# A change to a kernel

A Trainium2 kernel in Tile. Each change is traced through the code before it is run; then its result is given, and at the end why.

## The inputs

From the reference program:

~~~python
D_MODEL = 2048
BATCH = 1
SEQ = 256
DEPTH = 1
HEAD_DIM = 128
GDN_HEADS = 8
MOBA_HEADS = 8
GDN_WIDTH = GDN_HEADS * HEAD_DIM
MOBA_WIDTH = MOBA_HEADS * HEAD_DIM
MIX_WIDTH = GDN_WIDTH + MOBA_WIDTH
CONV_WIDTH = 4
GDN_CHUNK = 64
MOBA_BLOCK = 256
MOBA_TOPK = 3
MOBA_Q_CHUNK = 32
N_GROUPS = 4
EXPERTS_PER_GROUP = 8
N_EXPERTS = N_GROUPS * EXPERTS_PER_GROUP
TOPK_IN_GROUP = 2
D_EXPERT = 512
EXPERT_ROW_BLOCK = 128
RMS_EPS = 1e-6
NEG_INF = -1e30
IN_SPLITS = (GDN_WIDTH, GDN_WIDTH, GDN_WIDTH, GDN_WIDTH, GDN_HEADS, GDN_HEADS, MOBA_WIDTH, MOBA_WIDTH, MOBA_WIDTH)
IN_PROJ_WIDTH = 4 * GDN_WIDTH + 2 * GDN_HEADS + 3 * MOBA_WIDTH
kernel_name = 'hybrid_gdn_moba_hier_moe_block'
_drawn_inputs = setup_inputs
def setup_inputs(seed: int = 0) -> dict:
    key = jax.random.key(seed)
    ks = jax.random.split(key, 20)
    f32 = jnp.float32
    def nrm(k, shape, scale):
        return jax.random.normal(k, shape, f32) * scale
    x = nrm(ks[0], (BATCH, SEQ, D_MODEL), 1.0)
    norm_mix_w = 1.0 + nrm(ks[1], (DEPTH, D_MODEL), 0.02)
    w_in = nrm(ks[2], (DEPTH, D_MODEL, IN_PROJ_WIDTH), D_MODEL ** -0.5)
    gdn_conv_w = nrm(ks[3], (DEPTH, CONV_WIDTH, 3 * GDN_WIDTH), CONV_WIDTH ** -0.5)
    gdn_A_log = jnp.log(jax.random.uniform(ks[4], (DEPTH, GDN_HEADS), f32, 1.0, 16.0))
    dt = jnp.exp(jax.random.uniform(ks[5], (DEPTH, GDN_HEADS), f32, float(np.log(1e-3)), float(np.log(1e-1))))
    gdn_dt_bias = dt + jnp.log(-jnp.expm1(-dt))
    gdn_out_norm_w = 1.0 + nrm(ks[6], (DEPTH, HEAD_DIM), 0.02)
    moba_out_norm_w = 1.0 + nrm(ks[7], (DEPTH, HEAD_DIM), 0.02)
    w_out = nrm(ks[8], (DEPTH, MIX_WIDTH, D_MODEL), MIX_WIDTH ** -0.5)
    norm_ffn_w = 1.0 + nrm(ks[9], (DEPTH, D_MODEL), 0.02)
    w_router_group = nrm(ks[10], (DEPTH, D_MODEL, N_GROUPS), D_MODEL ** -0.5)
    b_router_group = nrm(ks[11], (DEPTH, N_GROUPS), 0.01)
    w_router_expert = nrm(ks[12], (DEPTH, D_MODEL, N_EXPERTS), D_MODEL ** -0.5)
    b_router_expert = nrm(ks[13], (DEPTH, N_EXPERTS), 0.01)
    w_expert_gate = nrm(ks[14], (DEPTH, N_EXPERTS, D_MODEL, D_EXPERT), D_MODEL ** -0.5)
    w_expert_up = nrm(ks[15], (DEPTH, N_EXPERTS, D_MODEL, D_EXPERT), D_MODEL ** -0.5)
    w_expert_down = nrm(ks[16], (DEPTH, N_EXPERTS, D_EXPERT, D_MODEL), D_EXPERT ** -0.5)
    norm_final_w = 1.0 + nrm(ks[17], (D_MODEL,), 0.02)
    return {'x': x, 'norm_mix_w': norm_mix_w, 'w_in': w_in, 'gdn_conv_w': gdn_conv_w,
            'gdn_A_log': gdn_A_log, 'gdn_dt_bias': gdn_dt_bias, 'gdn_out_norm_w': gdn_out_norm_w,
            'moba_out_norm_w': moba_out_norm_w, 'w_out': w_out, 'norm_ffn_w': norm_ffn_w,
            'w_router_group': w_router_group, 'b_router_group': b_router_group,
            'w_router_expert': w_router_expert, 'b_router_expert': b_router_expert,
            'w_expert_gate': w_expert_gate, 'w_expert_up': w_expert_up,
            'w_expert_down': w_expert_down, 'norm_final_w': norm_final_w}
def setup_inputs(seed=0):
    import zlib
    import numpy as np
    out = dict(_drawn_inputs(seed))
    spreads = {}
    factors = {'gdn_out_norm_w': 3.711,
     'b_router_group': 23.316,
     'norm_final_w': 7.977,
     'moba_out_norm_w': 3.942,
     'norm_ffn_w': 2.849,
     'b_router_expert': 8.0}
    for name, (base, spread) in spreads.items():
        noise = np.random.default_rng([zlib.crc32(name.encode()), seed]).standard_normal(out[name].shape)
        drawn = base * np.exp(spread * noise) if base else spread * noise
        out[name] = jnp.asarray(drawn.astype(out[name].dtype))
    for name, factor in factors.items():
        out[name] = (out[name] * factor).astype(out[name].dtype)
    return out
~~~

## The kernel

This version passes the check below. Parts that the changes do not touch are left out, as marked.

~~~python
import itertools
from contextlib import ExitStack
import concourse.bass as bass
import concourse.tile as tile
from concourse import mybir
from concourse._compat import with_exitstack
F32 = mybir.dt.float32
F32R = mybir.dt.float32r
BF = mybir.dt.bfloat16
I32 = mybir.dt.int32
AF = mybir.ActivationFunctionType
OP = mybir.AluOpType
AX = mybir.AxisListType
PSUM = bass.MemoryType.PSUM
DRAM = bass.MemoryType.DRAM
D = 2048
T = 256
HD = 128
NK = D // 128
NE = 32
EB, NATB = 8, 3
FE = 512
SL = 64
EPS = 1e-6
BIG = 1e30
NX, NA = 2, 5
FIRST = "x" * NX + "a" * NA + "mrm"
ROUND = "x" * NX + "a" * NA + "mm"
NQ = NE // 4
PFI, PF0 = 3, 1
XA, XB = 2, 4
WARM = (10, 2, 2)
HT = 4
LASTS = ((0, 0, 512), (1, 0, 512), (0, 512, 512), (1, 512, 512), (0, 1024, 512), (1, 1024, 512), (0, 1536, 512),
         (1, 1536, 256), (1, 1792, 256))
BS = 128 * 128 + 128
def bcast_rows(ap, offset, n, parts=128):
    return bass.AP(tensor=ap.tensor, offset=ap.offset + offset, ap=[[0, parts], [1, n]])
@with_exitstack
def tile_block(ctx, tc, x, norm_mix_w, w_in, conv_w, A_log, dt_bias, gonw, monw, w_out, nfw,
               w_rg, b_rg, w_re, b_re, w_g, w_u, w_d, nfinal, out, dbg=None):
    nc = tc.nc
    def dump(name, ap):
        if dbg is not None and name in dbg:
            nc.sync.dma_start(dbg[name], ap)
    pool = ctx.enter_context
    cst = pool(tc.tile_pool(name="cst", bufs=1))
    xp = pool(tc.tile_pool(name="xp", bufs=1))
    pp = pool(tc.tile_pool(name="pp", bufs=1, space=PSUM))
    drp = pool(tc.tile_pool(name="drp", bufs=1, space=DRAM))
    wxm = pool(tc.tile_pool(name="wxm", bufs=1, reuse_waits="tile"))
    rawp = pool(tc.tile_pool(name="rawp", bufs=1, reuse_waits="tile"))
    lstk = ExitStack()
    late = lstk.enter_context(tc.tile_pool(name="late", bufs=1))
    ring = lstk.enter_context(tc.tile_pool(name="ring", bufs=1))
    xtp = pool(tc.tile_pool(name="xtp", bufs=1, side="right", reuse_waits="tile"))
    pre = ExitStack()
    prc = pre.enter_context(tc.tile_pool(name="prc", bufs=1, side="right"))
    order = ExitStack()
    order.enter_context(tc.manual_schedule())
    def ps_proj(name):
        return pp.tile([128, 512], F32, name=name, tag="pj", bufs=4)
    def ps_tmp(name):
        return pp.tile([128, 512], F32, name=name, tag="pt", bufs=4)
    xs = xp.tile([128, 2, D], F32, name="xs")
    xv = x.rearrange("o (b p) d -> (o p) b d", p=128)
    def load_x(c0, n):
        for b in range(2):
            nc.sync.dma_start(xs[:, b, c0:c0 + n], xv[:, b, c0:c0 + n])
    rn = xp.tile([16, 128], F32, name="rn")
    nc.sync.dma_start(rn, norm_mix_w.rearrange("o (c p) -> (o c) p", p=128))
    load_x(0, 512)
    di = prc.tile([128, 128], I32, name="di")
    nc.gpsimd.iota(di, pattern=[[1, 128]], base=0, channel_multiplier=-1)
    ident = cst.tile([128, 128], F32, name="ident")
    nc.vector.tensor_scalar(ident, di, 0.0, None, op0=OP.is_equal)
    mhalf = cst.tile([128, 16], F32, name="mhalf")
    nc.vector.memset(mhalf, -0.5)
    ones1 = prc.tile([128, 1], F32, name="ones1")
# ... lines 80 to 82 left out
    nfe = cst.tile([128, 16], F32, name="nfe")
    colw = prc.tile([128, 114], F32, name="colw")
    nfr = prc.tile([128, 16], F32, name="nfr")
# ... lines 86 to 89 left out
    xhl = [[xtp.tile([128, NK // 2, T], F32R, name="xt" + c, tag="xw", bufs=2 * NX) for _ in range(2)] for c in "hl"]
    xh, xl = ([t[k // 8][:, k % 8] for k in range(NK)] for t in xhl)
    work = pre.enter_context(tc.tile_pool(name="work", bufs=1, side="right"))
    def wt(name, shape, tag=None, bufs=2, dt=F32):
        return work.tile(shape, dt, name=name, tag=tag or name, bufs=bufs)
    r0 = wt("r0", [128, 128], "E", EB)
    nc.gpsimd.dma_start(r0[0:96], conv_w.rearrange("o t (c p) -> (o t c) p", p=128))
    nc.gpsimd.dma_start(r0[96:97], gonw)
    nc.gpsimd.dma_start(r0[97:98], monw)
    r1 = wt("r1", [16, 128], "E", EB)
    nc.gpsimd.dma_start(r1, nfw.rearrange("o (c p) -> (o c) p", p=128))
    wba = wt("wba", [128, NK, 16], "E", EB)
    nc.gpsimd.dma_start(wba, w_in[0, :, 4096:4112].rearrange("(k p) c -> p k c", p=128))
    aexp = prc.tile([128, 8], F32, name="aexp")
    dtb = prc.tile([128, 8], F32, name="dtb")
    wr = late.tile([128, NK, 36], F32, name="wr")
    brow = cst.tile([128, 36], F32, name="brow")
    tile_of = lambda k: slice(k // 8 * 1024 + k % 8, k // 8 * 1024 + k % 8 + 1017, 8)
    def later_loads():
        nc.sync.dma_start(aexp, bcast_rows(A_log, 0, 8))
        nc.sync.dma_start(dtb, bcast_rows(dt_bias, 0, 8))
        yield
        nc.sync.dma_start(wr[:, :, 0:4], w_rg.rearrange("o (k p) n -> (o p) k n", p=128))
        yield
        nc.sync.dma_start(wr[:, :, 4:36], w_re.rearrange("o (k p) n -> (o p) k n", p=128))
        yield
        nc.sync.dma_start(nfe.rearrange("p (h k) -> p h k", k=8), nfw.rearrange("o (h p k) -> (o p) h k", p=128, k=8))
        nc.sync.dma_start(brow[:, 0:4], bcast_rows(b_rg, 0, 4))
        nc.sync.dma_start(brow[:, 4:36], bcast_rows(b_re, 0, 32))
        yield
    ss = prc.tile([128, 2, 4], F32, name="ss")
    rr = prc.tile([128, 2], F32, name="rr")
    R = prc.tile([128, T], F32, name="R")
    def norm_steps():
# ... lines 124 to 132 left out
        nc.vector.reduce_sum(rr, ss, axis=AX.X)
        nc.vector.tensor_scalar(rr, rr, 1.0 / D, EPS, op0=OP.mult, op1=OP.add)
        nc.gpsimd.tensor_tensor(rr, rr, mhalf[:, 0:2], op=OP.pow)
        yield
        dg = wt("dg", [128, 3, 128], "E", EB)
# ... lines 138 to 145 left out
    def x_step(k):
        pt = ps_tmp("px")
        for b in range(2):
            nc.tensor.transpose(pt[:, b * 128:(b + 1) * 128], xs[:, b, k * 128:(k + 1) * 128], ident)
        nc.scalar.activation(xh[k], pt[:, 0:256], AF.Copy, scale=nmc(k))
        nc.vector.scalar_tensor_tensor(xl[k], pt[:, 0:256], nmc(k), xh[k].bitcast(F32),
                                       op0=OP.mult, op1=OP.subtract)
    GK, GQ, GV, GZ, MQ, MK, MV = 1024, 0, 2048, 3072, 4112, 5136, 6160
    chunks = [("gk", 0), ("gq", 0), ("gv", 0), ("gz", 0), ("mv", 0), ("gk", 1), ("gq", 1), ("gv", 1),
              ("mk", 0), ("mq", 0), ("mk", 1), ("gz", 1), ("mq", 1), ("mv", 1),
              ("wo", 0), ("wo", 1), ("wo", 2), ("wo", 3)]
    base = {"gk": GK, "gq": GQ, "gv": GV, "gz": GZ, "mk": MK, "mq": MQ, "mv": MV, "wo": 0}
    raws, splits = {}, {}
    RAWB, SPB = 4, 6
    def load(n):
        kind, hf = chunks[n // 16]
        src = w_out if kind == "wo" else w_in
        c0, k0 = base[kind] + hf * 512, n % 16
        t = rawp.tile([128, 2, 512], F32, name="w_raw", tag="raw", bufs=RAWB)
        if n in (4, 6, 8):
            load_x(256 * n - 512, 512)
        v = src[0, k0 * 128:(k0 + 2) * 128, c0:c0 + 512].rearrange("(k p) c -> p k c", p=128)
        for i in (0, 1) if n == 0 else [slice(0, 2)]:
            nc.sync.dma_start(t[:, i], v[:, i])
        raws[n], raws[n + 1] = t[:, 0], t[:, 1]
    def split(n):
        hi = ring.tile([128, 512], F32R, name="w_hi", tag="hi", bufs=SPB)
        nc.scalar.copy(hi, raws[n])
        lo = ring.tile([128, 512], F32R, name="w_lo", tag="lo", bufs=SPB)
        nc.vector.tensor_sub(lo, raws.pop(n), hi.bitcast(F32))
        splits[n] = (hi, lo)
    NT = 16 * len(chunks)
    ahead = [0, 0]
    def stream(n):
        while ahead[0] < min(NT, n + 2 * RAWB, 2 * n + 8):
            load(ahead[0])
            ahead[0] += 2
        while ahead[1] < min(NT, n + SPB - 1, 2 * n + 1):
            split(ahead[1])
            ahead[1] += 1
    def unit_T(pb, n):
        k = n % 16
        wh, wl = splits.pop(n)
        for c in range(4):
            o, cs = quarter(pb, c), slice(c * 128, (c + 1) * 128)
            nc.tensor.matmul(o, wh[:, cs], xh[k], start=(k == 0 and c % 2 == 0), stop=False, skip_group_check=True)
            nc.tensor.matmul(o, wh[:, cs], xl[k], start=False, stop=False, skip_group_check=True)
        for c in range(4):
            o, cs = quarter(pb, c), slice(c * 128, (c + 1) * 128)
            nc.tensor.matmul(o, wl[:, cs], xh[k], start=False, stop=(k == NK - 1), skip_group_check=True)
    def unit_N(pb, n, ah, al):
        k = n % 16
        wh, wl = splits.pop(n)
        for b in range(2):
            bs = slice(b * 128, (b + 1) * 128)
            nc.tensor.matmul(pb[b], ah[:, bs], wh, start=(k == 0), stop=False)
            nc.tensor.matmul(pb[b], al[:, bs], wh, start=False, stop=False)
        for b in range(2):
            nc.tensor.matmul(pb[b], ah[:, b * 128:(b + 1) * 128], wl, start=False, stop=(k == NK - 1))
    tasks = []
    clock = [0]
    def push(gen, delay=0, tail=False):
        tasks.append([clock[0] + delay, gen, tail])
    def tick(budget=3):
        clock[0] += 1
        for t in list(tasks):
            if not budget:
                break
            if t[0] <= clock[0]:
                budget -= 1
                try:
                    t[0] = clock[0] + (next(t[1]) or GAP)
                except StopIteration:
                    tasks.remove(t)
    GAP = 2
    tri_ = wt("tri", [128, 2, 128], "E", EB)
    tri_le, tri_gt = tri_[:, 0], tri_[:, 1]
    stri_bf = cst.tile([128, 128], BF, name="stri_bf")
    ones_bf = cst.tile([128, 128], BF, name="ones_bf")
    NEGD = prc.tile([128, 384], F32, name="NEGD")
    iot = cst.tile([128, SL], F32, name="iot")
    dsc = cst.tile([128, 32], F32, name="dsc")
    idc = prc.tile([128, 8, 32], F32, name="idc")
    dY = drp.tile([1, 8 * BS], F32, name="dY")
    wbs = wt("wbs", [128, NK, 32], "E", EB, F32R)
    beta = prc.tile([128, 2, 8], F32, name="beta")
    negG = prc.tile([128, 2, 8], F32, name="negG")
    suf = prc.tile([128, 8], F32, name="suf")
    drow = drp.tile([2, 8, 2, 128], F32, name="drow")
    pba = ps_tmp("pba")
    fold = prc.tile([32, 16], F32, name="fold")
    def more_consts():
        nc.gpsimd.iota(iot, pattern=[[1, SL]], base=1, channel_multiplier=0, allow_small_or_imprecise_dtypes=True)
        nc.gpsimd.iota(dsc, pattern=[[-1, 32]], base=32, channel_multiplier=0, allow_small_or_imprecise_dtypes=True)
        nc.vector.tensor_scalar(tri_le, di, 0.0, None, op0=OP.is_ge)
        nc.vector.tensor_scalar(tri_gt, di, 0.0, None, op0=OP.is_lt)
        nc.vector.tensor_scalar(stri_bf, di, 0.0, None, op0=OP.is_gt)
        nc.vector.memset(ones_bf, 1.0)
        yield
        dd = wt("cd", [128, 384], "E", EB)
        for c, bs in ((0, 0), (1, 128), (2, 0)):
            nc.gpsimd.iota(dd[:, c * 128:(c + 1) * 128], pattern=[[-1, 128]], base=bs, channel_multiplier=1,
                           allow_small_or_imprecise_dtypes=True)
        for c, bs in ((0, 0), (1, 128), (2, 0)):
            nc.gpsimd.affine_select(out=NEGD[:, c * 128:(c + 1) * 128], in_=dd[:, c * 128:(c + 1) * 128],
                                    pattern=[[-1, 128]], compare_op=OP.is_ge, fill=BIG, base=bs, channel_multiplier=1)
        yield
        nc.vector.tensor_mul(wr, wr, nfr[:, :, None].to_broadcast([128, NK, 36]))
        yield
        zr = wt("zr", [128, 516], "E", EB)
        nc.vector.memset(zr, 0.0)
        ones = wt("o32", [128, 8, 32], "E", EB)
        nc.vector.memset(ones, 1.0)
        yield
        for i in range(2):
            nc.sync.dma_start(dY.rearrange("c f -> (c f)").rearrange("(a p f) -> p a f", p=128, f=516)[:, i], zr)
        for g in range(4):
            ps = slice(32 * g, 32 * g + 32)
            nc.gpsimd.affine_select(out=idc[ps], in_=ones[ps], pattern=[[-1, 8], [1, 32]], compare_op=OP.is_equal,
                                    fill=0.0, base=-8 * g, channel_multiplier=0)
    def ba_step(k):
        nc.tensor.matmul(pba[0:32, 0:256], wbs[:, k, :], xh[k], start=(k == 0), stop=False, skip_group_check=True)
        nc.tensor.matmul(pba[0:16, 0:256], wbs[:, k, 0:16], xl[k], start=False, stop=(k == NK - 1),
                         skip_group_check=True)
    def decay_task():
        bas = wt("bas", [32, T], "s2", 4)
        nc.scalar.copy(bas, pba[0:32, 0:256])
        nc.vector.tensor_add(fold, ident[0:32, 0:16], ident[0:32, 16:32])
        yield 2
        pz = ps_tmp("pzz")
        zz = wt("zz", [128, 2, 16], "sm", 5)
        for b in range(2):
            nc.tensor.matmul(pz[:, b * 16:(b + 1) * 16], bas[:, b * 128:(b + 1) * 128], fold, start=(b == 0), stop=True,
                             skip_group_check=True)
        for b in range(2):
            nc.vector.tensor_scalar(zz[:, b], pz[:, b * 16:(b + 1) * 16], rr[:, b:b + 1], None, op0=OP.mult)
        nc.vector.tensor_scalar(zz[:, :, 0:8], zz[:, :, 0:8], -1.0, None, op0=OP.mult)
        nc.vector.tensor_add(zz[:, :, 8:16], zz[:, :, 8:16], dtb[:, None, :].to_broadcast([128, 2, 8]))
        sa, sb, sc, sp = (wt(n, [128, 2, 16], "sm", 5) for n in ("sa", "sb", "sc", "sp"))
        nc.scalar.activation(sa, zz, AF.Abs)
        nc.scalar.activation(sa, sa, AF.Exp, scale=-1.0)
        nc.scalar.activation(aexp, aexp, AF.Exp)
        yield 2
        nc.vector.scalar_tensor_tensor(beta, zz[:, :, 0:8], 0.0, sa[:, :, 0:8], op0=OP.is_lt, op1=OP.max)
        nc.vector.tensor_scalar(sc[:, :, 0:8], sa[:, :, 0:8], 1.0, None, op0=OP.add)
        nc.vector.reciprocal(sc[:, :, 0:8], sc[:, :, 0:8])
        nc.vector.tensor_mul(beta, beta, sc[:, :, 0:8])
        yield 1
        nc.vector.tensor_scalar(sb, sa, 2.0, None, op0=OP.add)
        nc.vector.reciprocal(sb, sb)
        nc.vector.tensor_mul(sa, sa, sb)
        nc.vector.tensor_mul(sb, sa, sa)
        nc.vector.tensor_scalar(sc, sb, 1.0 / 19, None, op0=OP.mult)
        for n in (17, 15, 13, 11):
            nc.vector.scalar_tensor_tensor(sc, sc, 1.0 / n, sb, op0=OP.add, op1=OP.mult)
        yield 2
        for n in (9, 7, 5, 3):
            nc.vector.scalar_tensor_tensor(sc, sc, 1.0 / n, sb, op0=OP.add, op1=OP.mult)
        nc.vector.scalar_tensor_tensor(sc, sc, 1.0, sa, op0=OP.add, op1=OP.mult)
        nc.vector.tensor_scalar(zz, zz, 0.0, None, op0=OP.max)
        nc.vector.scalar_tensor_tensor(sp, sc, 2.0, zz, op0=OP.mult, op1=OP.add)
        gg = prc.tile([128, 2, 8], F32, name="gg")
        for b in range(2):
            nc.vector.scalar_tensor_tensor(gg[:, b], sp[:, b, 8:16], -1.0, aexp, op0=OP.mult, op1=OP.mult)
        yield 3
        pg = ps_tmp("pg")
        nc.tensor.matmul(pg[:, 0:16], tri_le, gg.rearrange("p b h -> p (b h)"), start=True, stop=True,
                         skip_group_check=True)
        nc.tensor.matmul(pg[:, 16:24], tri_gt, gg[:, 0], start=False, stop=True, skip_group_check=True)
        rows = prc.tile([128, 2, 8, 2], F32, name="rows")
        nc.vector.tensor_copy(rows[:, 1], pg[:, 0:16].rearrange("p (b h) -> p h b", b=2))
        nc.vector.tensor_sub(rows[:, 0], rows[:, 1], sp[:, :, 0:8].rearrange("p b h -> p h b"))
        nc.vector.tensor_scalar(negG, pg[:, 0:16].rearrange("p (b h) -> p b h", b=2), -1.0, None, op0=OP.mult)
        nc.vector.tensor_copy(suf, pg[:, 16:24])
        yield
        pr = ps_tmp("pr")
        nc.tensor.transpose(pr[:32, 0:128], rows.rearrange("p a h b -> p (a h b)"), ident)
        rsb = prc.tile([32, 128], F32, name="rsb")
        nc.scalar.copy(rsb, pr[:32, 0:128])
        yield
        nc.sync.dma_start(drow.rearrange("a h b t -> (a h b) t"), rsb)
        push(decay(0), 3)
    E = {}
    def decay(hf):
        heads = range(4 * hf, 4 * hf + 4)
        for H in heads:
            e = wt("E", [128, 6, 128], "E", EB)
            E[H] = e
            off = drow.offset + H * 256
            nc.sync.dma_start(e[:, 0:4].rearrange("p (a b) t -> p a (b t)", a=2),
                              bass.AP(tensor=drow.tensor, offset=off, ap=[[0, 128], [2048, 2], [1, 256]]))
            nc.sync.dma_start(e[:, 4:6],
                              bass.AP(tensor=drow.tensor, offset=off + 128, ap=[[0, 128], [2048, 2], [1, 128]]))
            yield 1
        yield 1
        for H in heads:
            e = E[H]
            for s, op in ((0, OP.is_gt), (2, OP.is_ge), (4, OP.is_gt), (5, OP.is_ge)):
                nc.gpsimd.affine_select(out=e[:, s], in_=e[:, s], pattern=[[1, 128]], compare_op=op, fill=-BIG, base=0,
                                        channel_multiplier=-1)
            yield 1
        for H in heads:
            e = E[H]
            nc.scalar.activation(e[:, 0:4:2], e[:, 0:4:2], AF.Exp, bias=negG[:, 0, H:H + 1])
            nc.scalar.activation(e[:, 1:4:2], e[:, 1:4:2], AF.Exp, bias=suf[:, H:H + 1])
            nc.scalar.activation(e[:, 4:6], e[:, 4:6], AF.Exp, bias=negG[:, 1, H:H + 1])
            if H % 2:
                yield 1
    def quarter(pb, h):
        return pb[h // 2][:, (h % 2) * 256:(h % 2) * 256 + 256]
    def conv_silu(pb, c0, dst):
        for hp in (0, 2):
            q = [quarter(pb, hp + i) for i in range(2)]
            cc = [wt("cc", [128, 2, T], "E", EB) for _ in range(2)]
            ss_, ts = [c[:, 0] for c in cc], [c[:, 1] for c in cc]
            for i in range(2):
                nc.vector.tensor_mul(ss_[i], q[i], R)
                nc.vector.scalar_tensor_tensor(ts[i], q[i], cw(3, c0 + hp + i), R, op0=OP.mult, op1=OP.mult)
            yield 2
            for tap in (2, 1, 0):
                s = 3 - tap
                for i in range(2):
                    nc.vector.scalar_tensor_tensor(ts[i][:, s:T], ss_[i][:, 0:T - s], cw(tap, c0 + hp + i), ts[i][:, s:T],
                                                   op0=OP.mult, op1=OP.add)
            yield 2
            for i in range(2):
                nc.scalar.activation(dst(hp + i), ts[i], AF.Silu)
            yield 1
    kq, bv, zs, pss, YY = {}, {}, {}, {}, {}
    def qk_task(hf, la, pb):
        c0 = base["gk"] if la == 0 else base["gq"]
        sqs = []
        def dst(h):
            if la == 0:
                kq[4 * hf + h] = wt("kq", [128, 2, T], "kq", 5)
            return kq[4 * hf + h][:, la]
        yield from conv_silu(pb, c0 // 128 + 4 * hf, dst)
        for h in range(4):
            s2 = wt("s2", [128, T], "s2", 4)
            nc.scalar.activation(s2, kq[4 * hf + h][:, la], AF.Square)
            sqs.append(s2)
            if h % 2:
                yield 2
        if la == 0:
            pss[hf] = ps_tmp("pss")
        for h in range(4):
            for b in range(2):
                c = (h * 2 + la) * 2 + b
                nc.tensor.matmul(pss[hf][:, c:c + 1], sqs[h][:, b * 128:(b + 1) * 128], ones1,
                                 start=(la == 0 and h == 0 and b == 0), stop=True, skip_group_check=True)
        if la == 0:
            return
        rk = wt("rk", [128, 4, 2, 2], "rk", 1)
        psv = pss[hf][:, 0:16].rearrange("p (h a b) -> p h a b", h=4, a=2)
        nc.vector.tensor_scalar(rk[:, :, 0], psv[:, :, 0], EPS, None, op0=OP.add)
        nc.vector.tensor_scalar(rk[:, :, 1], psv[:, :, 1], EPS, float(HD), op0=OP.add, op1=OP.mult)
        rkf = rk.rearrange("p h a b -> p (h a b)")
        nc.gpsimd.tensor_tensor(rkf, rkf, mhalf, op=OP.pow)
        yield 4
        prk = ps_tmp("prk")
        nc.tensor.transpose(prk[:16, 0:128], rkf, ident)
        rks = wt("rks", [16, 128], "rks", 1)
        nc.scalar.copy(rks, prk[:16, 0:128])
        yield
        drk = drp.tile([16, 128], F32, name=f"drk{hf}")
        nc.sync.dma_start(drk, rks)
        yield
        RN = [wt("RN", [128, 2, T], "YY", 4) for _ in range(4)]
        for h in range(4):
            nc.sync.dma_start(RN[h].rearrange("p a t -> p (a t)"), bcast_rows(drk, h * 512, 512))
        yield
        for h in range(4):
            nc.gpsimd.tensor_mul(kq[4 * hf + h], kq[4 * hf + h], RN[h])
            yield 1
        for h in range(4):
            H = 4 * hf + h
            e = E[H]
            p0 = ps_tmp("pA0")
            nc.tensor.matmul(p0, kq[H][:, 0, 0:128], kq[H].rearrange("p a t -> p (a t)"), start=True, stop=True)
            e0 = e[:, 0:4].rearrange("p s t -> p (s t)")
            nc.vector.tensor_mul(e0, p0, e0)
            p1 = ps_tmp("pA1")
            p1v = p1[:, 0:256].rearrange("p (a t) -> p a t", a=2)
            nc.tensor.matmul(p1v, kq[H][:, 0, 128:256], kq[H][:, :, 128:256], start=True, stop=True)
            nc.vector.tensor_mul(e[:, 4:6], p1v, e[:, 4:6])
            yield 1
            nc.sync.dma_start(square(dU[hf], h), e[:, 0:5:4])
        yield
        side.append(inverse(hf))
    side = []
    def side_step():
        if side:
            try:
                next(side[0])
            except StopIteration:
                side.pop(0)
    def inverse(hf):
        UB = wt("UB", [128, 32, 32], "nat", NATB)
        for g in range(4):
            nc.sync.dma_start(UB[32 * g:32 * g + 32], blocks(dU[hf], 0, 32))
        YB = wt("YB", [128, 8, 32], "YB", 1)
        nc.vector.tensor_copy(YB, idc)
        for _ in range(6):
            yield
        nc.vector.memset(UB.rearrange("p j k -> p (j k)")[:, 0:1024:33], -1.0)
        for j in range(30, -1, -1):
            n = 32 - j
            pr = wt("ybp", [128, 8, 32], "ybp", 1)[:, :, 0:n]
            nc.vector.tensor_tensor(pr, UB[:, j, None, j:32].to_broadcast([128, 8, n]), YB[:, :, j:32], op=OP.mult)
            yield
            nc.vector.tensor_reduce(YB[:, :, j:j + 1], pr, axis=AX.X, op=OP.add, negate=True)
            yield
        for g in range(4):
            nc.sync.dma_start(blocks(dY, 8 * 128 * g, 8), YB[32 * g:32 * g + 32])
        push(heads(hf), 3)
    def heads(hf):
        for h in range(4):
            y = wt("YY", [128, 2, 2, 128], "YY", 4)
            YY[4 * hf + h] = y
            nc.sync.dma_start(y[:, 1], square(dY, h))
            push(head_task(4 * hf + h), 5)
            yield 1
    dU = [drp.tile([1, 8 * BS], F32, name=f"dU{hf}") for hf in range(2)]
    def square(t, h):
        return bass.AP(tensor=t.tensor, offset=t.offset + 2 * h * BS, ap=[[128, 128], [BS, 2], [1, 128]])
    def blocks(t, off, rows):
        return bass.AP(tensor=t.tensor, offset=t.offset + off, ap=[[BS // 4, 32], [128, rows], [1, 32]])
    def v_task(hf, pb):
        vs = {}
        def dst(h):
            vs[h] = wt("vT", [128, T], "s2", 4)
            return vs[h]
        yield from conv_silu(pb, base["gv"] // 128 + 4 * hf, dst)
        yield 1
        for h in range(4):
            H = 4 * hf + h
            pv = ps_tmp("pv")
            bv[H] = wt("bv", [128, 2, 128], "bv", 5)
            for b in range(2):
                nc.tensor.transpose(pv[:, b * 128:(b + 1) * 128], vs[h][:, b * 128:(b + 1) * 128], ident)
            for b in range(2):
                nc.scalar.activation(bv[H][:, b], pv[:, b * 128:(b + 1) * 128], AF.Copy, scale=beta[:, b, H:H + 1])
            yield 1
    def z_evac(hf, pb):
        z = wt("zs", [128, 2, 512], "nat", NATB)
        for b in range(2):
            nc.scalar.activation(z[:, b], pb[b], AF.Silu, scale=rr[:, b:b + 1])
        for h in range(4):
            zs[4 * hf + h] = z[:, :, h * 128:(h + 1) * 128]
    def out_head(og, h, wcol):
        pt = ps_tmp("pto")
        for b in range(2):
            nc.tensor.transpose(pt[:, b * 128:(b + 1) * 128], og[:, b], ident)
        mh, ml = mx["h", h // 8][:, h % 8], mx["l", h // 8][:, h % 8]
        nc.scalar.activation(mh, pt[:, 0:256], AF.Copy, scale=wcol)
        nc.vector.scalar_tensor_tensor(ml, pt[:, 0:256], wcol, mh.bitcast(F32),
                                       op0=OP.mult, op1=OP.subtract)
    done = [0]
    def head_task(H):
        e, y = E[H], YY[H]
        L0, A0, L1, A1 = e[:, 0:2], e[:, 2:4], e[:, 4], e[:, 5]
        U = [L0[:, 0], L1]
        nc.vector.transpose(y[:, 0].rearrange("p b t -> p (b t)"), y[:, 1].rearrange("p b t -> p (b t)"))
        ZT = wt("ZT", [128, 2, 64], "ZT", 4)
        for n in (32, 64):
            pz = ps_tmp("pz")
            pzv = pz[:, 0:256].rearrange("p (b t) -> p b t", b=2)
            lows = [(slice(r, r + n), slice(r + n, r + 2 * n)) for r in range(0, 128, 2 * n)]
            for a, c in lows:
                for b in range(2):
                    nc.tensor.matmul(pzv[c, b, 0:n], U[b][a, c], y[a, 1, b, a], start=(b == 0), stop=True,
                                     skip_group_check=True)
            for i, (a, c) in enumerate(lows):
                if i:
                    nc.vector.tensor_copy(ZT[c, :, 0:n], pzv[c, :, 0:n])
                else:
                    nc.scalar.copy(ZT[c, :, 0:n], pzv[c, :, 0:n])
            yield
            py = ps_tmp("py")
            pyv = py[:, 0:256].rearrange("p (b t) -> p b t", b=2)
            for a, c in lows:
                for b in range(2):
                    nc.tensor.matmul(pyv[a, b, 0:n], ZT[c, b, 0:n], y[c, 0, b, c], start=(b == 0), stop=True,
                                     skip_group_check=True)
            if n == 32:
                a, c = lows[0]
                for b in range(2):
                    nc.tensor.matmul(pyv[c, b, 0:n], y[c, 0, b, c], ZT[c, b, 0:n], start=(b == 0), stop=True,
                                     skip_group_check=True)
                nc.scalar.activation(y[c, 1, :, a], pyv[c, :, 0:n], AF.Copy, scale=-1.0)
            for a, c in lows:
                nc.vector.tensor_scalar(y[a, 0, :, c], pyv[a, :, 0:n], -1.0, None, op0=OP.mult)
# ... lines 538 to 559 left out
        yield 1
        nc.vector.tensor_scalar(so, so, 1.0 / HD, EPS, op0=OP.mult, op1=OP.add)
        nc.gpsimd.tensor_tensor(so, so, mhalf[:, 0:2], op=OP.pow)
        yield 1
        for b in range(2):
# ... lines 565 to 573 left out
    def mkq_task(hf, la, pb):
        for h in range(4):
            if la == 0:
                kq[8 + 4 * hf + h] = wt("mkq", [128, 2, T], "kq", 5)
            nc.vector.tensor_mul(kq[8 + 4 * hf + h][:, la], quarter(pb, h), R)
            if h % 2:
                yield 1
        if la:
            push(att_task(hf), 1)
    def att_task(hf):
        halves = ((0, slice(0, 128)), (1, slice(128, 384)))
        mxs = {}
        for h in range(6):
            if h < 4:
                H = 4 * hf + h
# ... lines 589 to 594 left out
                nc.vector.scalar_tensor_tensor(s, NEGD, -(2.0 ** -(H + 1)) / scale, ps[:, 0:384],
                                               op0=OP.mult, op1=OP.add)
                m = wt("mx", [128, 2], "so", 6)
                for b, sl in halves:
# ... lines 599 to 601 left out
            if 1 <= h < 5:
                H = 4 * hf + h - 1
# ... lines 604 to 608 left out
            if h >= 2:
                H = 4 * hf + h - 2
# ... lines 611 to 617 left out
    def mix_done(hf):
        half[hf] += 1
        if half[hf] == 2:
            push(pv_task(hf, 2 - hf), 2 - hf)
    def mv_evac(hf, pb):
        mvv[hf] = wt("mv", [128, 2, 512], "nat", NATB)
        for b in range(2):
            nc.scalar.activation(mvv[hf][:, b], pb[b], AF.Copy, scale=rr[:, b:b + 1])
    def pv_task(hf, gap):
        pos, ogs, sos = {}, {}, {}
        for h in range(8):
            if h < 4:
                H = 4 * hf + h
                v_ = mvv[hf][:, :, h * 128:(h + 1) * 128]
                P = PT[H][:, 1]
# ... lines 633 to 645 left out
            if 1 <= h < 5:
                so = sos[h - 1]
                nc.vector.tensor_scalar(so, so, 1.0 / HD, EPS, op0=OP.mult, op1=OP.add)
                nc.gpsimd.tensor_tensor(so, so, mhalf[:, 0:2], op=OP.pow)
            if 2 <= h < 6:
                i = h - 2
# ... lines 652 to 659 left out
    def keep_warm(n):
        pw = ps_tmp("pw")
        for _ in range(n):
            nc.tensor.matmul(pw[:, 0:128], ident, ident, start=True, stop=True)
# ... lines 664 to 666 left out
    def column_steps():
        pc = ps_tmp("pc")
        nc.tensor.transpose(pc[:, 0:98], r0[:98], ident[:98, :98])
        nc.tensor.transpose(pc[:, 128:144], r1, ident[:16, :16])
        nc.vector.tensor_copy(colw[:, 0:98], pc[:, 0:98])
        nc.vector.tensor_copy(nfr, pc[:, 128:144])
        yield
        nc.scalar.copy(wbs[:, :, 0:16], wba)
        nc.vector.tensor_sub(wbs[:, :, 16:32], wba, wbs[:, :, 0:16].bitcast(F32))
        yield
    while ahead[0] < 8:
        load(ahead[0])
        ahead[0] += 2
# ... lines 680 to 687 left out
    for n in range(16 * 14):
# ... lines 689 to 708 left out
        if n == 0:
            for i in range(2):
                t = wxm.tile([128, 2, NK // 2, T], F32R, name="mhl", tag="wm", bufs=2)
# ... lines 712 to 734 left out
    r2 = cst.tile([128, 2], F32, name="r2")
    s2p = cst.tile([128, 2, 4], F32, name="s2p")
    prt = ps_tmp("prt")
    prv = prt[:, 0:72].rearrange("p (b n) -> p b n", b=2)
    def transpose_x2(k, pt):
        for b in range(2):
            nc.tensor.transpose(pt[:, b * 128:(b + 1) * 128], xs[:, b, k * 128:(k + 1) * 128], ident)
        return pt
    def route(k, xt):
        for b in range(2):
            nc.tensor.matmul(prv[:, b], xt[:, b * 128:(b + 1) * 128], wr[:, k], start=(k == 0 and b == 0),
                             stop=(k == NK - 1), skip_group_check=True)
    def last_columns(pb):
# ... lines 748 to 751 left out
        xt = {k: ring.tile([128, 512], F32, name="xt4", tag="hi", bufs=SPB)[:, 0:256] for k in range(12, 16)}
# ... lines 753 to 763 left out
    def residual(c, pb):
        n = 512
        for c0 in range(c * 512, (c + 1) * 512, n):
            for b in range(2):
                nc.vector.tensor_add(xs[:, b, c0:c0 + n], xs[:, b, c0:c0 + n], pb[b][:, c0 - c * 512:c0 - c * 512 + n])
        for b in range(2):
            nc.scalar.activation(pb[b], xs[:, b, c * 512:(c + 1) * 512], AF.Square, accum_out=s2p[:, b, c:c + 1])
    def router_task(c):
        xts = {}
        for k in range(4 * c, 4 * c + 6):
            if k < 4 * c + 4:
                pt = transpose_x2(k, ps_tmp("px2"))
                xts[k] = late.tile([128, T], F32, name="xt", bufs=3)
# ... lines 777 to 783 left out
    def kind_from(n):
        return itertools.islice(itertools.chain(FIRST, itertools.cycle(ROUND)), n, None)
    wx, ready, used = {"x": []}, [], [0]
    def raw_tiles(n):
        return [rawp.tile([128, 2, 512], F32, name="acc", tag="raw", bufs=RAWB) for _ in range(n)]
    def next_kind():
        used[0] += 1
        return next(kind_from(used[0] - 1))
    def wslot(kind):
        if kind == "r":
            return raw_tiles(4)
        if kind == "x":
            if len(wx["x"]) < 2 * NX:
                ts = [xtp.tile([128, 2048], F32, name="wx", tag="xw", bufs=2 * NX) for _ in range(2)]
# ... lines 798 to 800 left out
        elif kind == "a":
            ts = [wx["a"].tile([128, 4096], F32, name="we", tag="we", bufs=NA)]
        else:
            ts = [wxm.tile([128, 4096], F32, name="wm", tag="wm", bufs=2)]
        return [t.rearrange("p (k c) -> p k c", c=512) for t in ts]
    def fetch(srcs):
# ... lines 807 to 813 left out
        for i, (_, j, t, v) in enumerate(sorted(steps, key=lambda s: s[:2])):
            if i:
                yield ks[j]
            nc.sync.dma_start(t, v)
        yield [[ts[i * len(ts) // 8][:, i % (8 // len(ts))] for i in range(8)] for ts in (a, b)]
    def quad_loads(g):
# ... lines 820 to 825 left out
        if g == NQ - 1:
            rooms = {}
            for pr, c0, n in LASTS:
# ... lines 829 to 833 left out
                for j, ts in enumerate(rooms[pr]):
# ... lines 835 to 837 left out
                    for i, v in enumerate(vs):
                        src = w_d[0, es[2 * pr + j], i * m * 128:(i + 1) * m * 128, c0:c0 + n]
                        nc.sync.dma_start(v, src.rearrange("(f p) c -> p f c", p=128))
                    out.append([vs[f // m][:, f % m] for f in range(4)])
                yield out
# ... lines 843 to 850 left out
    def load_step():
        if asked[0] is None:
            gen[0] += 1
            gen[1] = quad_loads(gen[0])
            next(gen[1])
        t = next(gen[1])
        while t is not None and not isinstance(t, str):
            ready.append(t)
            t = next(gen[1], None)
        asked[0] = t
    def weights():
        while not ready:
            load_step()
        return ready.pop(0)
    due = 0
    for n in range(16 * 14, NT):
# ... lines 867 to 872 left out
        if n % 16 == 15:
# ... lines 874 to 876 left out
            else:
                while tasks:
                    tick(8)
                last_columns(pb)
        if "a" not in wx and all(t[2] for t in tasks):
            pre.close()
            wx["a"] = pool(tc.tile_pool(name="wxa", bufs=1, side="right", reuse_waits="tile"))
# ... lines 884 to 890 left out
    ep = pool(tc.tile_pool(name="ep", bufs=1, reuse_waits="tile"))
    st = lambda n, shape, dt=F32: ep.tile(shape, dt, name=n)
    def one_hots(g):
        oh = ep.tile([128, 2, 4, SL], F32R, name="oh", bufs=1)
        for b in range(2):
            nc.vector.tensor_tensor(oh[:, b], iot[:, None, :].to_broadcast([128, 4, SL]),
                                    slot[:, b, 4 * g:4 * g + 4, None].to_broadcast([128, 4, SL]), op=OP.is_equal)
        return oh
    def pieces(name, shape):
        return [ep.tile(shape, F32R, name=name + c, tag="part" + c, bufs=2) for c in "hl"]
    def parts(half, h, engine=nc.vector):
        src = xs[:, :, half * 1024:(half + 1) * 1024].rearrange("p b (i k) -> p b k i", k=8)[:, :, 2 * h:2 * h + 2]
        hi, lo = pieces("x", [128, 2, 2, 128])
        nc.scalar.copy(hi, src)
        engine.tensor_sub(lo, src, hi.bitcast(F32))
        return hi, lo
    def to_hidden(ph, k0):
        hT = ep.tile([128, 2, 4 * SL], F32, name="hT", bufs=HT)
        nc.vector.tensor_tensor(hT, ph.rearrange("p (k s) -> p k s", k=2),
                                nfe[:, k0:k0 + 2, None].to_broadcast([128, 2, 4 * SL]), op=OP.mult)
        return hT
    def gather(oh, half, h, xp=None):
        ph = ps_tmp("ph")
        hi, lo = xp or parts(half, h)
        for w in (hi, lo):
            for b in range(2):
                for i in range(2):
                    nc.tensor.matmul(ph[:, i * 256:(i + 1) * 256], w[:, b, i],
                                     oh[:, b].rearrange("p e s -> p (e s)"), start=(w is hi and i + b == 0),
                                     stop=(w is lo and b == 1), skip_group_check=True)
        return to_hidden(ph, 8 * half + 2 * h)
    def hidden(pgu, half, hT, h, pr, ws):
        for i in range(2):
            kk = 2 * h + i
            for j in range(2):
                c0 = (2 * pr + j) * SL
                nc.tensor.matmul(pgu[j * SL:(j + 1) * SL], hT[:, i, c0:c0 + SL], ws[j][kk],
                                 start=(half + kk == 0), stop=(half == 1 and kk == 7))
    def banks():
        return [[ps_proj("pgate"), ps_proj("pup")] for _ in range(2)]
    def first_part():
        oh, pgu = one_hots(0), banks()
        ws = weights()
        hTs = [gather(oh, 0, h, first_parts[h]) for h in range(2)]
        for h in range(4):
            hidden(pgu[0][0], 0, hTs[h], h, 0, ws)
            if h < 2:
                hTs.append(gather(oh, 0, h + 2))
        return oh, hTs, pgu
    while 2 * len(ready) < len(FIRST):
        load_step()
    nc.vector.reduce_sum(r2, s2p, axis=AX.X)
    nc.vector.tensor_scalar(r2, r2, 1.0 / D, EPS, op0=OP.mult, op1=OP.add)
    nc.gpsimd.tensor_tensor(r2, r2, mhalf[:, 0:2], op=OP.pow)
    first_parts = [parts(0, h, nc.gpsimd) for h in range(2)]
    lg = st("lg", [128, 2, 36])
    for b in range(2):
        nc.vector.scalar_tensor_tensor(lg[:, b], prv[:, b], r2[:, b:b + 1], brow, op0=OP.mult, op1=OP.add)
    dump("lg", lg)
    keep_warm(WARM[0])
# ... lines 951 to 968 left out
    for _ in first_max(el, E8, m1, o1, eone):
        next(groups, None)
    nc.vector.scalar_tensor_tensor(em, o1, -BIG, el, op0=OP.mult, op1=OP.add)
    ogb = ogr[:, :, :, None].to_broadcast(E8)
    Mi = [st(f"M{i}", [128, 2, 32], BF) for i in range(2)]
    Mb = st("Mb", [128, 2, 32], BF)
    pq, pn = ps_tmp("pq"), ps_tmp("pn")
    def count(i, o):
        M = Mi[i]
        nc.vector.tensor_mul(M.rearrange("p b (g e) -> p b g e", e=8), o, ogb)
        nc.tensor.matmul(pq[:, 0:32], stri_bf, M[:, 0], start=(i == 0), stop=(i == 1), skip_group_check=True)
        nc.tensor.matmul(pq[:, 32:64], ones_bf, M[:, 0], start=False, stop=False, skip_group_check=True)
        nc.tensor.matmul(pq[:, 32:64], stri_bf, M[:, 1], start=False, stop=(i == 1), skip_group_check=True)
        for b in range(2):
            nc.tensor.matmul(pn[:, 0:32], ones_bf, M[:, b], start=(i == 0 and b == 0), stop=(i == 1 and b == 1))
# ... lines 984 to 993 left out
    nc.vector.scalar_tensor_tensor(slot, pq[:, 0:64].rearrange("p (b e) -> p b e", b=2), 1.0, Mb,
                                   op0=OP.add, op1=OP.mult)
    start = [first_part()]
    t4, ptg, w1, w2 = st("t4", G4), st("ptg", G1), st("w1", E1), st("w2", E1)
    GMr = st("GMr", [128, 2, 33])
    GM = GMr[:, :, 0:32]
# ... lines 1000 to 1007 left out
    nc.vector.reciprocal(ptg, ptg)
    nc.vector.tensor_scalar(w1, w2, 1.0, None, op0=OP.add)
    nc.vector.reciprocal(w1, w1)
    nc.vector.tensor_mul(w1v, w1v, ogr)
# ... lines 1012 to 1016 left out
    key = st("key", [128, 32])
    nc.vector.scalar_tensor_tensor(key, pn[:, 0:32], float(SL), dsc, op0=OP.is_gt, op1=OP.mult)
    k8 = st("k8", [128, 8])
    nc.vector.max(k8, key)
    nov = st("nov", [128, 1])
    nc.vector.tensor_scalar(k8, k8, 0.0, None, op0=OP.is_gt)
    nc.vector.reduce_sum(nov, k8, axis=AX.X)
    novi = st("novi", [1, 1], I32)
    nc.vector.tensor_copy(novi, nov[0:1])
    nc.scalar.activation(t4, t4, AF.Silu)
    GO = st("GO", [128, 2, 32])
    nc.vector.scalar_tensor_tensor(GO, slot, SL + 0.5, GM, op0=OP.is_gt, op1=OP.mult)
    dump("GM", GM)
    dump("slot", slot)
    order.close()
    pool(tc.manual_schedule(engines={mybir.EngineType.SP}))
    def overflow(n, noh):
        room = [wslot(next_kind())[0][:, 0:4] for _ in range(2)]
        with tc.For_i(0, n, 1):
            nc.vector.tensor_copy(noh, noh)
            cur = ep.tile([128, 1], F32, name="ov_cur")
            nc.vector.reduce_max(cur, key, axis=AX.X)
            oh = ep.tile([128, 32], F32, name="ov_oh")
            nc.vector.tensor_scalar(oh, key, cur, None, op0=OP.is_equal)
            go = ep.tile([128, 2], F32, name="ov_go")
            gs = ep.tile([128, 2, 32], F32, name="ov_gs")
# ... lines 1043 to 1046 left out
            ei = ep.tile([1, 1], I32, name="ov_ei")
            nc.vector.tensor_scalar(ei, cur[0:1], -1.0, 32.0, op0=OP.mult, op1=OP.add)
            e = nc.sync.value_load(ei, min_val=0, max_val=NE - 1)
            pgu = [[ps_proj(f"ovg{b}"), ps_proj(f"ovu{b}")] for b in range(2)]
            for q in range(4):
                r0 = q // 2 * 1024
                for i, w in enumerate((w_g, w_u)):
                    nc.sync.dma_start(room[i], w[0, bass.ds(e, 1), r0:r0 + 1024, :]
                                      .rearrange("o (p k) c -> (o p) k c", k=8)[:, q % 2 * 4:q % 2 * 4 + 4])
                for h in range(2):
# ... lines 1057 to 1069 left out
            for b in range(2):
                hg = ep.tile([128, 512], F32, name="hg")
# ... lines 1072 to 1076 left out
                hgT.append(ep.tile([128, 4, 128], F32, name="hgT", bufs=2))
                nc.scalar.copy(hgT[b].rearrange("p f s -> p (f s)"), pht)
            for c in range(4):
                wt = room[c % 2]
                nc.sync.dma_start(wt, w_d[0, bass.ds(e, 1), :, c * 512:(c + 1) * 512]
                                  .rearrange("o (f p) c -> (o p) f c", p=128))
                for b in range(2):
# ... lines 1084 to 1086 left out
                    nc.vector.scalar_tensor_tensor(acc(b, c * 512), py, go[:, b:b + 1], acc(b, c * 512),
                                                   op0=OP.mult, op1=OP.add)
    def acc(b, c0, n=512):
        return wx["acc"][2 * b + c0 // 1024][:, c0 // 512 % 2, c0 % 512:c0 % 512 + n]
    def quad(g, last):
# ... lines 1092 to 1094 left out
        for half in range(2):
# ... lines 1096 to 1106 left out
            if half == 0:
                for pr in range(2):
# ... lines 1109 to 1115 left out
                    GT.append(ep.tile([128, 2, 128], F32R, name="GT", bufs=2))
                    nc.scalar.copy(GT[pr].rearrange("p b t -> p (b t)"), pgt[:, 0:256])
                    sl.append(ep.tile([128, 2], F32, name="sl", bufs=4))
# ... lines 1119 to 1124 left out
        for pr in range(2):
            hg = ep.tile([128, 512], F32, name="hg")
# ... lines 1127 to 1133 left out
            hgT.append(ep.tile([128, 4, 128], F32, name="hgT", bufs=2))
            nc.scalar.copy(hgT[pr].rearrange("p f s -> p (f s)"), pht)
        if not last and g < NQ - 2:
            noh = one_hots(g + 1)
            nhT = [gather(noh, 0, h) for h in range(4)]
        if g == 0:
            wx["acc"] = raw_tiles(4)
        def split_y(pr, n, py):
            yh, yl = (t[:, 0:n] for t in pieces("y", [128, 512]))
            nc.scalar.activation(yh, py[:, 0:n], AF.Copy, scale=sl[pr][:, 1:2])
            nc.vector.scalar_tensor_tensor(yl, py[:, 0:n], sl[pr][:, 1:2], yh.bitcast(F32), op0=OP.mult, op1=OP.subtract)
            return yh, yl
        def combine(pr, c0, n, ys, then=None):
            for b in range(2):
                pc = ps_tmp("pcm")
                for i, y in enumerate(ys):
                    m = GT[pr][:, b]
                    nc.tensor.matmul(pc[:, 0:n], m if len(ys) == 2 else m.bitcast(F32), y, start=(i == 0),
                                     stop=(i == len(ys) - 1))
                nc.vector.tensor_add(acc(b, c0, n), acc(b, c0, n) if g + pr else xs[:, b, c0:c0 + n], pc[:, 0:n])
                if then:
                    then(b, c0, n, pc)
        for pr in range(0 if last else 2):
# ... lines 1157 to 1164 left out
            for c in range(4):
                combine(pr, c * 512, 512, split_y(pr, 512, py[c]))
        if not last:
            if g < NQ - 2:
                start.append((noh, nhT, None))
            return
        fnb = [ep.tile([128, 512], F32, name="fnb", tag="hT", bufs=HT) for _ in range(4)]
        for c in range(4):
            nc.gpsimd.dma_start(fnb[c][0:1], nfinal[c * 512:(c + 1) * 512].rearrange("(o d) -> o d", o=1))
            nc.gpsimd.partition_broadcast(fnb[c], fnb[c][0:1], channels=128)
        fixed = ExitStack()
        fixed.enter_context(tc.manual_schedule())
        parts_ = [(pr, c0 + o, min(n, 512), o) for pr, c0, n in LASTS for o in range(0, n, 512)]
        sums = [p for p in parts_ if p[0]]
        sf = cst.tile([128, 2, len(sums)], F32, name="sf")
        rf = cst.tile([128, 2], F32, name="rf")
        fn = lambda c0, n: fnb[c0 // 512][:, c0 % 512:c0 % 512 + n]
        late_cols = [p[1] for p in sums[-2:]]
        def norm_part(b, c0, n, pc):
            i = [p[1] for p in sums].index(c0)
            if b and c0 == late_cols[-1]:
                nc.vector.scalar_tensor_tensor(pc[:, 0:n], acc(b, c0, n), 1.0, acc(b, c0, n), op0=OP.mult, op1=OP.mult,
                                               accum_out=sf[:, b, i:i + 1])
            else:
                nc.scalar.activation(pc[:, 0:n], acc(b, c0, n), AF.Square, accum_out=sf[:, b, i:i + 1])
            if c0 not in late_cols:
                nc.vector.tensor_mul(acc(b, c0, n), acc(b, c0, n), fn(c0, n))
        held = None
        for pr, c0, n, o in parts_:
# ... lines 1194 to 1200 left out
            if c0 == late_cols[-1]:
                y = ep.tile([128, 512], F32, name="hg")[:, 0:n]
# ... lines 1203 to 1209 left out
        pre_ = cst.tile([128, 2], F32, name="pre_")
        nc.vector.reduce_sum(pre_, sf[:, :, 0:len(sums) - 1], axis=AX.X)
        nc.vector.tensor_scalar(pre_, pre_, 1.0 / D, EPS, op0=OP.mult, op1=OP.add)
        combine(*held)
        ov_ = out.rearrange("o (b p) d -> (o p) b d", p=128)
        for b in range(2):
            nc.vector.scalar_tensor_tensor(rf[:, b:b + 1], sf[:, b, len(sums) - 1:], 1.0 / D, pre_[:, b:b + 1],
                                           op0=OP.mult, op1=OP.add)
            nc.gpsimd.tensor_tensor(rf[:, b:b + 1], rf[:, b:b + 1], mhalf[:, 0:1], op=OP.pow)
        for b in range(2):
            for q in range(4):
# ... lines 1221 to 1225 left out
                else:
                    nc.vector.tensor_scalar(a, a, rf[:, b:b + 1], None, op0=OP.mult)
                nc.sync.dma_start(ov_[:, b, q * 512:(q + 1) * 512], a)
        fixed.close()
    def last_quad(noh):
        start.append((noh, [gather(noh, 0, h) for h in range(4)], None))
        quad(NQ - 1, True)
# ... lines 1233 to 1245 left out
_INS = ['x', 'norm_mix_w', 'w_in', 'gdn_conv_w', 'gdn_A_log', 'gdn_dt_bias', 'gdn_out_norm_w', 'moba_out_norm_w',
        'w_out', 'norm_ffn_w', 'w_router_group', 'b_router_group', 'w_router_expert', 'b_router_expert',
        'w_expert_gate', 'w_expert_up', 'w_expert_down', 'norm_final_w']
_OUTS = [((1, 256, 2048), 'float32')]
def kernel(**inputs):
# ... lines 1251 to 1257 left out
    for name in _INS:
        a = _np.ascontiguousarray(inputs[name])
        arrays[f"in_{name}_dram"] = a
        args.append(nc.dram_tensor(f"in_{name}_dram", a.shape, _mybir.dt.from_np(a.dtype), kind="ExternalInput").ap())
    for i, (shape, dtype) in enumerate(_OUTS):
        dt = _mybir.dt.from_np(_np.dtype(dtype))
        args.append(nc.dram_tensor(f"out_{i}_dram", shape, dt, kind="ExternalOutput").ap())
# ... lines 1265 to 1270 left out
~~~

## The check

Each version is built for the chip and then run in the instruction-level simulator with its race detector on. The run must end, and the outputs must be finite and agree with the reference within bounds. A version can fail by a data race, a semaphore race, a deadlock, NaN or inf, wrong values, a read of memory that it has not written, or a refusal by the build. The simulator fills memory that was never written with NaN and refuses most reads of bytes that still belong to an earlier tile. Tile gives a tile its slot at its first write; tiles of one tag take their slots in the order in which the code first writes them, while other ready work may be reordered; a deadlock over slots is found when the kernel is built.

## Change 1, to the kernel above

~~~diff
--- before.py
+++ after.py
@@ -325,7 +325,7 @@
         yield
         nc.sync.dma_start(drow.rearrange("a h b t -> (a h b) t"), rsb)
         push(decay(0), 3)
-    E = {}
+    E, decayed = {}, set()
     def decay(hf):
         heads = range(4 * hf, 4 * hf + 4)
         for H in heads:
@@ -334,14 +334,12 @@
             off = drow.offset + H * 256
             nc.sync.dma_start(e[:, 0:4].rearrange("p (a b) t -> p a (b t)", a=2),
                               bass.AP(tensor=drow.tensor, offset=off, ap=[[0, 128], [2048, 2], [1, 256]]))
-            nc.sync.dma_start(e[:, 4:6],
-                              bass.AP(tensor=drow.tensor, offset=off + 128, ap=[[0, 128], [2048, 2], [1, 128]]))
-            yield 1
+            yield 2
         yield 1
         for H in heads:
             e = E[H]
-            for s, op in ((0, OP.is_gt), (2, OP.is_ge), (4, OP.is_gt), (5, OP.is_ge)):
-                nc.gpsimd.affine_select(out=e[:, s], in_=e[:, s], pattern=[[1, 128]], compare_op=op, fill=-BIG, base=0,
+            for s, r, op in ((0, 0, OP.is_gt), (2, 2, OP.is_ge), (4, 1, OP.is_gt), (5, 3, OP.is_ge)):
+                nc.gpsimd.affine_select(out=e[:, s], in_=e[:, r], pattern=[[1, 128]], compare_op=op, fill=-BIG, base=0,
                                         channel_multiplier=-1)
             yield 1
         for H in heads:
@@ -349,6 +347,7 @@
             nc.scalar.activation(e[:, 0:4:2], e[:, 0:4:2], AF.Exp, bias=negG[:, 0, H:H + 1])
             nc.scalar.activation(e[:, 1:4:2], e[:, 1:4:2], AF.Exp, bias=suf[:, H:H + 1])
             nc.scalar.activation(e[:, 4:6], e[:, 4:6], AF.Exp, bias=negG[:, 1, H:H + 1])
+            decayed.add(H)
             if H % 2:
                 yield 1
     def quarter(pb, h):
@@ -406,10 +405,10 @@
         nc.tensor.transpose(prk[:16, 0:128], rkf, ident)
         rks = wt("rks", [16, 128], "rks", 1)
         nc.scalar.copy(rks, prk[:16, 0:128])
-        yield
+        yield 5
         drk = drp.tile([16, 128], F32, name=f"drk{hf}")
         nc.sync.dma_start(drk, rks)
-        yield
+        yield 3
         RN = [wt("RN", [128, 2, T], "YY", 4) for _ in range(4)]
         for h in range(4):
             nc.sync.dma_start(RN[h].rearrange("p a t -> p (a t)"), bcast_rows(drk, h * 512, 512))
@@ -419,6 +418,8 @@
             yield 1
         for h in range(4):
             H = 4 * hf + h
+            while H not in decayed:
+                yield 1
             e = E[H]
             p0 = ps_tmp("pA0")
             nc.tensor.matmul(p0, kq[H][:, 0, 0:128], kq[H].rearrange("p a t -> p (a t)"), start=True, stop=True)
~~~

### Trace

1. The hunks in order.
 - `E, decayed = {}, set()`: a new Python set, with no device memory.
 - `decay`, loads: the DMA into `e[:, 4:6]` goes, and the pause per head grows from 1 to 2. Tag "E" (8 slots), DRAM `drow`.
 - `decay`, masks: slices 4 and 5 are now produced from slices 1 and 3.
 - `decay`, exponentials: `decayed.add(H)` follows the three activations.
 - `qk_task`: two pauses change from the default `GAP` of 2 to 5 and 3. They surround the `drk` store and the RN loads (tags "rks", "YY").
 - `qk_task`: `while H not in decayed: yield 1` precedes `e = E[H]` and the products pA0 and pA1 (tags "kq", "pt", "E").

2. Do slices 1 and 3 hold what slices 4 and 5 used to load? `drow` is `[2, 8, 2, 128]`, so its strides are 2048, 256, 128, 1. The remaining DMA reads `[[2048, 2], [1, 256]]` from `H * 256` into `e[:, 0:4]` viewed as a, (b t). Slice 0 is a=0 b=0, slice 1 is a=0 b=1, slice 2 is a=1 b=0, slice 3 is a=1 b=1. The removed DMA began 128 later with `[[2048, 2], [1, 128]]`, giving a=0 b=1 to slice 4 and a=1 b=1 to slice 5. The table `(4, 1, is_gt)`, `(5, 3, is_ge)` names exactly those sources and keeps the compare ops, so the bytes are equal.

3. Are slices 1 and 3 still raw when the selects read them? The second loop masks 0 from 0, 2 from 2, 4 from 1, 5 from 3; none writes 1 or 3. The activation on `e[:, 1:4:2]` comes in the third loop, after every select of the half. It overwrites what the selects read on another engine, and Tile makes the semaphore for that write-after-read because both accesses go through the tile `e`. Reads and writes of each select stay within one partition, so the Trainium skill's warning about one Pool instruction reading what a different Q7 core just wrote does not bite.

4. Are slices 4 and 5 written before use? Each select covers all 128 partitions and 128 columns of its output, and the activation on `e[:, 4:6]` follows. The tile takes its slot at the DMA into 0:4, earlier than these writes, so the release wait of the previous owner precedes them. The select operands are SBUF F32 `[128, 128]`, the same shape and dtype as before; only the input addresses of selects 4 and 5 differ.

5. Can `qk_task` take `e` before the exponentials? `nc.vector.tensor_mul(e0, p0, e0)` needs them traced first. The guard leaves its loop only after `decayed.add(H)`, which follows the three activations of that H. Trace order then gives the dependency order for each head.

6. Can the guard spin for ever during tracing? `tick` sets `t[0]` to clock + 1 and moves to the next task, so a spinning generator costs one of three budget units per tick and leaves two. `push(decay(0), 3)` ends `decay_task`, which does not depend on `qk_task`. The push of `decay(1)` is not in the printed lines. The former code read `E[H]` by key at that place, so `decay(1)` had already been started there, ahead of this point. Once started, `decay` contains only fixed pauses and ends.

7. Does the longer pause upset the tag "kq" with 5 slots? Take the start of qk for half 1, gq, as tick s. Conv steps fall at s, s+2, s+4, s+5, s+7, s+9; squares at s+10 and s+12; `pss` and `rk` at s+14; transpose at s+18. Then the `drk` store moves from s+20 to s+23, RN loads from s+22 to s+26, the four GpSimd products from s+24..27 to s+28..31, pA from s+28..31 to s+32..35. Budget misses and the push delays are in left-out lines.

8. Chunk gq 1 has index 6 and mk 0 has index 8, so with equal push delays and one tick per unit `mkq_task` starts at s+32. Its first step writes two "kq" tiles, its second, at s+33, two more. Tiles kq[4..7] hold four slots; the first mkq tile takes the fifth, and the rest follow the releases of kq[4], kq[5], kq[6]. The older qk task comes first in `tasks`, so kq[4] is last read in trace at s+32 and kq[5] at s+33, in time. For the fourth mkq tile the last reads of kq[6] are traced at s+34, one tick after the VectorE write that needs the slot.

9. Is that a cycle? VectorE would stand at that multiply until PE runs pA0 and pA1 of H=6. PE must first pass the units of those ticks; `stream` keeps `ahead[1]` up to `n + SPB - 1`, so splits through n+4 were already traced, before the stalled multiply. The kq[6] product with RN is at s+30 on GpSimd. The "pt" slots pA0 and pA1 of H=6 want were used by H=4 and 5, whose VectorE multiplies are traced at s+32 and s+33 ahead of the mkq step. On printed lines PE reaches pA1 of H=6, the slot frees and VectorE goes on. Other users of "pt" in those two ticks sit in left-out or task-dependent places, so this remains the tight spot.

10. Half 0: pA moves to about 36 ticks after gq 0 ends near n=31, while gk 1 writes "kq" only after n=95; wide room. For "YY", RN loads come later than before. For "E", four DMA starts spread over eight ticks rather than four; each decay tile is a single 8-slot entry as before, and the interleaving with "cc" tiles shifts by a few ticks. The push of `decay(1)` is unseen, so that order cannot be completed.

11. `inverse` reads `dU`, stored from `e[:, 0:5:4]`, slices 0 and 4, after the products; `head_task` reads 0:2, 2:4, 4 and 5. Their contents match the old ones by step 2.

12. Weighing: values are unchanged, the guard replaces reliance on timing, and new reads of slices 1 and 3 are closed by loop order and Tile's tracking. The riskiest new access is select 4 reading `e[:, 1]`, closed by the Exp of `e[:, 1:4:2]` coming in a later loop. A slot deadlock over "kq" or "E" from shifted ticks is the remaining possibility, without a printed cycle. The forecast is a pass.

Verdict before the run: it passes the check (chance of passing: 77 in 100).

### Result

The version passed the check. It also gave the right result on a Trainium2 chip.

## Why change 1 passed

A near version read memory that it had not written, or went out of bounds:

~~~text
RuntimeError: Attempt to read data for sbuf tensor E_3246 (id: 530) accessed memory that's uninitialized
~~~

From that version to this one:

~~~diff
--- before.py
+++ after.py
@@ -326,5 +326,5 @@
         nc.sync.dma_start(drow.rearrange("a h b t -> (a h b) t"), rsb)
         push(decay(0), 3)
-    E = {}
+    E, decayed = {}, set()
     def decay(hf):
         heads = range(4 * hf, 4 * hf + 4)
@@ -335,5 +335,5 @@
             nc.sync.dma_start(e[:, 0:4].rearrange("p (a b) t -> p a (b t)", a=2),
                               bass.AP(tensor=drow.tensor, offset=off, ap=[[0, 128], [2048, 2], [1, 256]]))
-            yield 4
+            yield 2
         yield 1
         for H in heads:
@@ -348,4 +348,5 @@
             nc.scalar.activation(e[:, 1:4:2], e[:, 1:4:2], AF.Exp, bias=suf[:, H:H + 1])
             nc.scalar.activation(e[:, 4:6], e[:, 4:6], AF.Exp, bias=negG[:, 1, H:H + 1])
+            decayed.add(H)
             if H % 2:
                 yield 1
@@ -418,4 +419,6 @@
         for h in range(4):
             H = 4 * hf + h
+            while H not in decayed:
+                yield 1
             e = E[H]
             p0 = ps_tmp("pA0")
~~~

The edit removes the DMA that filled slices 4 and 5 of each "E" tile at load time. Their first writer is now `affine_select(out=e[:, s], in_=e[:, r]`, traced some ticks later, so `qk_task` must not be traced ahead of it. `while H not in decayed: yield 1` keeps that: the loop ends only after `decayed.add(H)`, which follows the selects and all three Exp activations of that head. Tile derives dependencies from traced accesses, so a read traced before its writer gets no edge to it.

The near version had no guard and used `yield 4`. From a decay's first step its selects come at ticks 17 to 20 and its activations at 21 and 22; here they come at 9 to 12 and 13 and 14, plus any ticks lost to the budget. Its message names tile `E_3246`. Slices 0 to 3 are loaded by the remaining DMA, so the bytes are likely slices 4 and 5, and the reader likely `nc.vector.tensor_mul(e[:, 4:6], p1v, e[:, 4:6])`. The message gives neither reader nor half.

Contents are kept too: no select writes slices 1 or 3, and Exp of `e[:, 1:4:2]` comes in a later loop. The rule is in the code and the message; this version also gave the right result on the chip.

The trace in hindsight. Step 5 decided it: the guard leaves only after `decayed.add(H)`, so the selects and Exp that fill slices 4 and 5 are traced before the products. Steps 2 to 4 rightly close the new sources, their later overwrite and the first write.

The recounts hold: chunk indices 6 and 8 give 32 ticks, and the products move from s+28..31 to s+32..35. Steps 6, 7 and 10 lean on left-out pushes of `decay(1)` and the qk tasks. Step 8's "last read" of `kq` also assumes that the left-out lines of `head_task` do not read it. The build and run settle the open slot doubts over "kq", "pt" and "E": no deadlock arose. Whether the guard ever spins in this version is not shown, so the two runs do not tell whether the shorter pause alone would have been enough; the guard makes the order hold whatever the ticks.

To carry over. When an edit moves a tile's first write from an early load to a later step of another generator, check that every consumer is traced after that step, by an explicit condition and not by tick counts.
